# A change to a kernel

A Trainium2 kernel in Tile. Each change is traced through the code before it is run; then its result is given, and at the end why.

## The inputs

From the reference program:

~~~python
D_MODEL = 1024
BATCH = 1
SEQ = 256
DEPTH = 1
DEC_BATCH = 1
DEC_SEQ = 256
PAST_LEN = 128
GRID_W = 64
NA_HEADS = 16
NA_HEAD_DIM = 64
NA_WIDTH = NA_HEADS * NA_HEAD_DIM
WIN_R = 8
WIN_C = 16
QCB = WIN_C
KCB = 2 * WIN_C
NCB = GRID_W // QCB
SSD_EXPAND = 2
D_INNER = SSD_EXPAND * D_MODEL
SSD_HEAD_DIM = 64
SSD_HEADS = D_INNER // SSD_HEAD_DIM
SSD_GROUPS = 8
SSD_STATE = 128
SSD_CONV = 5
SSD_CHUNK = 128
CONV_CH = D_INNER + 2 * SSD_GROUPS * SSD_STATE
MEM_TOKENS = 256
MEM_HEADS = 4
MEM_HEAD_DIM = 256
MEM_WIDTH = MEM_HEADS * MEM_HEAD_DIM
N_BRANCH = 3
D_FF = 2816
IN_SIZES = (NA_WIDTH, NA_WIDTH, NA_WIDTH, MEM_WIDTH, D_INNER, CONV_CH, 2 * SSD_HEADS, N_BRANCH * D_MODEL)
IN_WIDTH = 3 * NA_WIDTH + MEM_WIDTH + D_INNER + CONV_CH + 2 * SSD_HEADS + N_BRANCH * D_MODEL
RMS_EPS = 1e-6
NEG_INF = -1e30
kernel_name = 'hybrid_na_ssd_memory_encoder'
_first_inputs = setup_inputs
_narrow_inputs = setup_inputs
~~~

The reference program's inputs, by name, type and shape:

~~~text
x_prompt: float32 [1, 256, 1024]
x_sample: float32 [1, 256, 1024]
mem_prompt: float32 [1, 256, 1024]
mem_sample: float32 [1, 256, 1024]
ffn1_norm: float32 [1, 1024]
ffn1_w_gate: float32 [1, 1024, 2816]
ffn1_w_up: float32 [1, 1024, 2816]
ffn1_w_down: float32 [1, 2816, 1024]
mix_norm: float32 [1, 1024]
w_in: float32 [1, 1024, 13376]
na_q_norm: float32 [1, 64]
na_k_norm: float32 [1, 64]
na_rpb: float32 [1, 16, 15, 31]
conv_w: float32 [1, 5, 4096]
conv_b: float32 [1, 4096]
dt_bias_f: float32 [1, 32]
dt_bias_b: float32 [1, 32]
a_log_f: float32 [1, 32]
a_log_b: float32 [1, 32]
ssd_d: float32 [1, 32]
ssd_norm: float32 [1, 2048]
mem_norm: float32 [1, 1024]
w_mem_kv: float32 [1, 1024, 2048]
mem_q_norm: float32 [1, 256]
mem_k_norm: float32 [1, 256]
w_br_na: float32 [1, 1024, 1024]
w_br_ssd: float32 [1, 2048, 1024]
w_br_mem: float32 [1, 1024, 1024]
w_out: float32 [1, 1024, 1024]
ffn2_norm: float32 [1, 1024]
ffn2_w_gate: float32 [1, 1024, 2816]
ffn2_w_up: float32 [1, 1024, 2816]
ffn2_w_down: float32 [1, 2816, 1024]
~~~

## The kernel

This version passes the check below. Parts that the changes do not touch are left out, as marked.

~~~python
from collections import deque
import numpy as np
import concourse.bass as bass
from concourse import mybir
F32 = mybir.dt.float32
F32R = mybir.dt.float32r
I32 = mybir.dt.int32
AF = mybir.ActivationFunctionType
ALU = mybir.AluOpType
AX = mybir.AxisListType
PSUM = bass.MemoryType.PSUM
D = 1024
NT = 512
KD = 8
DFF = 2816
CBLOCKS = ((0, 512), (512, 512), (1024, 512), (1536, 512), (2048, 512), (2560, 256))
RING, DEPTH, WARM = 9, 8, 10
PRODUCTS = (1, 2, 5, 6, 3, 7, 4)
BANKS = {1: "A", 2: "D", 5: "C", 6: "A", 3: "C", 7: "A", 4: "A"}
EPS = 1e-6
MAGIC = float(0x5F3759DF)
NEG = -1e30
KEY0 = (0, 8, 24, 32)
STRIP0 = (16, 8, 8, 0)
COL_V, COL_QM, COL_Z, COL_X, COL_B, COL_C, COL_DT, COL_G = (
    2048, 3072, 4096, 6144, 8192, 9216, 10240, 10304)
class Item:
    def __init__(self, src, nk, m, loads, sums=()):
        self.src, self.nk, self.m, self.loads, self.sums = src, nk, m, list(loads), list(sums)
ITEMS = []
def add_item(*args, **kw):
    ITEMS.append(Item(*args, **kw))
    return len(ITEMS) - 1
def plain(mat, k0, nk, col, m):
    n = f"c{len(ITEMS)}"
    return add_item(n, nk, m, [(n, (mat, k0, nk, col, m))])
def seven(p, key, block, nh):
    out = []
    for h in range(nh):
        n = lambda b: f"gu{key}.{h}.{b}"
        blk = lambda b: block(int(b[1]) - 1, int(b[2]) - 1, h)
        loads, src, sums = {1: (["B11"], "B11", []), 2: (["B21"], "B21", []), 5: (["B12"], "B11", [("B11", "B12")]),
                            6: (["B22"], "B11", [("B11", "B22")]), 3: ([], "B22", []), 7: ([], "B12", [("B12", "B22")]),
                            4: (["B21."], "B11", [("B11", "B21.")])}[p]
        _, _, nk, _, m = blk("B11")
        it = add_item(n(src), nk, m, [(n(b), blk(b)) for b in loads], [tuple(n(b) for b in t) for t in sums])
        out.append(("gu", (*key, p, h, nh), [it]))
    return out
def make_plan():
    s = []
    def a(kind, key, mat, col, ks=((0, 8),), m=128):
        s.append((kind, key, [plain(mat, k0, nk, col, m) for k0, nk in ks]))
    def quad(kind, q, mat, col):
        for c in range(4):
            s.append((kind, (q, c), [plain(mat, 2 * c, 2, col, 512)]))
    def ffn(f):
        before = None
        for ci, (c0, w) in enumerate(CBLOCKS + ((DFF, 0),)):
            n, down = w // 256, list(range(4)) if before else []
            def next_down():
                if down:
                    mp = down.pop(0)
                    s.append(("d", (f, ci - 1, mp), [plain(f + "_w_down", before[0], before[1], 256 * mp, 256)]))
            def part(p, ci=ci, c0=c0, w=w, n=n):
                s.extend(seven(p, (f, ci), lambda i, j, h: (f + ("_w_up", "_w_gate")[j], 4 * i + 4 // n * h, 4 // n, c0, w), n))
            if f == "ffn1" and ci == 0:
                for j, mat in enumerate(("_w_up", "_w_gate")):
                    for c in range(4):
                        s.append(("pl", (f, j, c), [plain(f + mat, 2 * c, 2, c0, w)]))
            else:
                for p in PRODUCTS if w else ():
                    if p == 4 and ci == 0:
                        rest = part
                        continue
                    part(p)
                    if p == 1 and ci == 1 and f == "ffn2":
                        rest(4)
                    if p in ((5, 6, 3, 7) if n == 2 else (5, 3, 7, 4)):
                        next_down()
            for _ in range(4):
                next_down()
            before = (c0 // 128, w // 128)
    def gate(br, j):
        a("gate", (br, j), "w_in", COL_G + 1024 * ("na", "ssd", "mem").index(br) + 128 * j)
    def branch(br, j):
        a("br", (br, j), "w_br_" + br, 128 * j, ks=((0, 8), (8, 8)) if br == "ssd" else ((0, 8),))
    ffn("ffn1")
    quad("km", 0, "w_mem_kv", 0)
# ... lines 89 to 104 left out
        for i, (ct, col) in enumerate(((16 + g, COL_B + 128 * g), (24 + g, COL_C + 128 * g), (2 * g, COL_X + 256 * g),
                                       (2 * g + 1, COL_X + 256 * g + 128))):
# ... lines 107 to 120 left out
PLAN = make_plan()
CHUNKS = list(dict.fromkeys(c for it in ITEMS for _, c in it.loads))
OFFS = dict(zip(CHUNKS, np.concatenate([[0], np.cumsum([128 * nk * m for _, _, nk, _, m in CHUNKS])]).tolist()))
WTOTAL = sum(128 * nk * m for _, _, nk, _, m in CHUNKS)
USES, SPLITS = {}, {}
# ... lines 126 to 129 left out
PCOLS = {}
# ... lines 131 to 135 left out
NPAR = _n
NCONST = 128 * 9
KEEP, EARLY, PG, LEND = 6, 4, 54, 4
TEMPS = set("rw e f e2 ca cb xt yq dg jk jn pm pmT nt npT bi st qbd kT nv mq ut mr a2h a2l s1 u2 p5 up sg af sf".split())
class Layer:
    def __init__(self, tc, ctx, aps):
        self.tc, self.nc, self.a = tc, tc.nc, aps
        nc = self.nc
        self.T, self.V, self.S, self.G = nc.tensor, nc.vector, nc.scalar, nc.gpsimd
        pool = lambda name, bufs, **kw: ctx.enter_context(tc.tile_pool(name=name, bufs=bufs, **kw))
# ... lines 146 to 153 left out
        self.dr = pool("dr", 1, space=bass.MemoryType.DRAM)
# ... lines 155 to 163 left out
    def name(self, p):
        self.uid += 1
        return f"{p}{self.uid}"
    def g(self, dt=F32, p="g", shape=(128, 512)):
        pl = self.pt if p in TEMPS else self.pg
        return pl.tile(list(shape), dt, tag="g", name=self.name(p))
    def small(self, n, p="s"):
        return self.ps_.tile([128, n], F32, tag="s%d" % (8 if n <= 8 else 32), name=self.name(p))
    def bank(self, p="m"):
        pl = self.pm if p in ("m", "q", "ac") else self.pd
        return pl.tile([128, 512], F32, tag="m", name=self.name(p))
    def par(self, name, i=0, rows=slice(0, 128)):
        c = PCOLS[name] + i
        return self.params[rows, c:c + 1]
    def link(self, n=1):
        while n and self.chain:
            self.chain.popleft()()
            n -= 1
    def tt(self, out, a, b, op):
        self.V.tensor_tensor(out=out, in0=a, in1=b, op=op)
        self.link()
    def ts(self, out, a, s1, op0, s2=None, op1=None):
        if op1 is None:
            self.V.tensor_scalar(out=out, in0=a, scalar1=s1, scalar2=None, op0=op0)
        else:
            self.V.tensor_scalar(out=out, in0=a, scalar1=s1, scalar2=s2, op0=op0, op1=op1)
        self.link()
    def stt(self, out, a, s, b, op0, op1):
        self.V.scalar_tensor_tensor(out=out, in0=a, scalar=s, in1=b, op0=op0, op1=op1)
        self.link()
    def act(self, out, x, f, **kw):
        self.S.activation(out=out, in_=x, func=f, **kw)
    def sub_hi(self, lo, x, hi):
        self.tt(lo, x, hi.bitcast(F32), ALU.subtract)
    def split_tile(self, x, p):
        hi, lo = self.g(F32R, p + "h"), self.g(F32R, p + "l")
        self.S.copy(hi, x)
        self.sub_hi(lo, x, hi)
        return hi, lo
    def split_gain(self, x, gain, p):
        hi, lo = self.g(F32R, p + "h"), self.g(F32R, p + "l")
        self.act(hi, x, AF.Copy, scale=gain)
        self.stt(lo, x, gain, hi.bitcast(F32), ALU.mult, ALU.subtract)
        return hi, lo
    def rsqrt(self, src, n, inv):
        v, y, t = self.small(n, "v"), self.small(n, "y"), self.small(n, "t")
        V, add = self.V, self.chain.append
        add(lambda: V.tensor_scalar(out=v, in0=src, scalar1=inv, scalar2=EPS, op0=ALU.mult, op1=ALU.add))
        add(lambda: V.tensor_scalar(out=y.bitcast(I32), in0=v.bitcast(I32), scalar1=-0.5, scalar2=MAGIC,
                                    op0=ALU.mult, op1=ALU.add))
        for _ in range(3):
            add(lambda: V.tensor_tensor(out=t, in0=y, in1=y, op=ALU.mult))
            add(lambda: V.scalar_tensor_tensor(out=t, in0=t, scalar=-0.5, in1=v, op0=ALU.mult, op1=ALU.mult))
            add(lambda: V.scalar_tensor_tensor(out=y, in0=t, scalar=1.5, in1=y, op0=ALU.add, op1=ALU.mult))
        return y
    def fetch(self, upto):
        while self.n_made <= min(upto, len(ITEMS) - 1):
            for n, chunk in ITEMS[self.n_made].loads[self.n_part:]:
                if len(self.live) + self.lent >= RING:
                    return
                self.live[n] = t = self.pf.tile([128, 1024], F32, tag="raw", name=self.name("wr"))
                size = chunk[2] * chunk[4]
                src = self.a["w"][OFFS[chunk]:OFFS[chunk] + 128 * size].rearrange("(p n) -> p n", p=128)
                self.nc.sync.dma_start(out=t[:, :size], in_=src)
                self.n_part += 1
            self.n_made, self.n_part = self.n_made + 1, 0
    def drop(self, n):
        self.left[n] -= 1
        if not self.left[n]:
            del self.live[n]
    def sums(self, upto):
        while self.n_sum <= min(upto, len(ITEMS) - 1):
            it = ITEMS[self.n_sum]
            if it.sums:
                self.fetch(self.n_sum)
            for d, x in it.sums:
                assert all(j < self.n_split or j >= self.n_sum for j in SPLITS[d])
                d, v = (self.live[z][:, :it.nk * it.m] for z in (d, x))
                self.tt(d, d, v, ALU.add)
                self.drop(x)
            self.n_sum += 1
    def ahead(self, ci):
        for i in range(self.n_split, min(ci + 3, len(ITEMS))):
# ... lines 247 to 251 left out
            hi = self.pw.tile([128, 1024], F32R, tag="hi", name=self.name("wh"))
            lo = self.pw.tile([128, 1024], F32R, tag="lo", name=self.name("wl"))
            self.S.copy(hi[:, :n], t[:, :n])
            self.tt(lo[:, :n], t[:, :n], hi[:, :n].bitcast(F32), ALU.subtract)
            self.drop(it.src)
            v = lambda z: z[:, :n].rearrange("p (k m) -> p k m", k=it.nk)
            self.split[i] = (v(hi), v(lo))
            self.n_split = i + 1
    def later(self, key, gen, need=()):
        self.queue.append((key, gen, need, self.n_slot))
    def step(self):
        for item in list(self.active) + [None] * self.width:
            if item is None:
# ... lines 265 to 269 left out
                item = self.queue.popleft()
                self.active.append(item)
            try:
                next(item[1])
# ... lines 274 to 276 left out
    def require(self, *keys):
        while not all(k in self.done for k in keys):
            if self.pending:
                self.evacuate()
            self.n_slot += 1
            self.step()
    def evacuate(self):
        p, self.pending = self.pending, []
        for f in p:
            f()
    def run(self):
        self.setup()
        for kind, key, items in PLAN:
# ... lines 290 to 294 left out
            if evac:
                self.pending.append(evac)
            self.step()
            if kind == "gate" and key[0] == "ssd":
                self.step()
            self.n_slot += 1
        self.evacuate()
    def setup(self):
        nc = self.nc
        self.consts = self.pc.tile([128, NCONST], F32, name="consts")
        self.params = self.pc.tile([128, NPAR], F32, name="params")
        dma = nc.sync.dma_start
        self.x = [self.g(p="x") for _ in range(KD)]
        self.warm()
        dma(out=self.params[:, :32], in_=self.a["params"][:, :32])
        for c in range(4):
            for k in (2 * c, 2 * c + 1):
                dma(out=self.x[k], in_=self.a["xT"][:, k, :])
            self.fetch(c)
        dma(out=self.consts[:, :256], in_=self.a["consts"][:, :256])
        self.fetch(6)
        dma(out=self.params[:, 32:], in_=self.a["params"][:, 32:])
        dma(out=self.consts[:, 256:], in_=self.a["consts"][:, 256:])
        c = lambda i, n=1: self.consts[:, 128 * i:128 * (i + n)]
        self.ident, self.ones, self.gele, self.lege = c(0), c(1), c(3, 2), c(6, 2)
        self.tri = (c(2, 2), c(4, 2))
        self.namask = c(8).rearrange("p (n k) -> p n k", n=4)
        self.lots = self.pc.tile([128, 4, 64], F32, name="lots")
        self.half = self.pc.tile([128, 32], F32, name="half")
        self.merged, self.gus = [None] * 8, {}
        self.oraw = {}
        self.o = {}
        self.scr_x = self.dr.tile([KD, 128, NT], F32, name="scr_x")
        self.scr_v = self.dr.tile([NT, D], F32, name="scr_v")
        self.scr_r = self.dr.tile([2, 32, 2, 256], F32, name="scr_r")
        self.scr_o = self.dr.tile([16, 128, NT], F32, name="scr_o")
        self.xs_start("ffn1")
        for k in range(KD):
            if k < 4:
                self.factor_x(1, k, k, 0)
                self.factor_x(0, k, k, 1)
            else:
                self.factor_x(2, k - 4, k, 0)
                self.factor_x(4, k - 4, k, 1)
            if k % 2 and k < 5:
                self.ahead(k // 2 - 2)
        for k in range(4):
            self.later(("X", "ffn1", k), self.t_x(k))
        self.later(("R", "ffn1"), self.t_squares())
        c0 = PCOLS["sn"]
        self.ts(self.half, self.params[:, c0:c0 + 32], 0.5, ALU.mult)
    def warm(self):
        z = self.g(p="af")
        self.G.memset(z, 0.0)
        ps = self.bank("wm")
        for _ in range(WARM):
            self.T.matmul(ps[:, :256], z[:, :128], z[:, :256], start=True, stop=True)
    def xs_start(self, which):
        self.acc, self.gname = None, which
        self.xs = {p: [None, None] for p in (0, *PRODUCTS)}
        self.rf = self.pc.tile([128, 8], F32, name="rf" + which)
    def sq_tile(self, x):
        q = self.g(p="sq")
        self.act(q, x, AF.Square)
        if self.acc is None:
            self.acc = q
        else:
            self.tt(self.acc, self.acc, q, ALU.add)
    def factor(self, p, k):
        if k % 2 == 0:
            n = "a2" if p == 0 else "s"
            self.xs[p][k // 2] = (self.g(F32R, n + "h"), self.g(F32R, n + "l"))
        return (z[:, k % 2 * 256:k % 2 * 256 + 256] for z in self.xs[p][k // 2])
    def factor_x(self, p, k, kt, r):
        hi, lo = self.factor(p, k)
        v, g = self.x[kt][:, 256 * r:256 * r + 256], self.par(self.gname, kt)
        self.act(hi, v, AF.Copy, scale=g)
        self.stt(lo, v, g, hi.bitcast(F32), ALU.mult, ALU.subtract)
    def t_x(self, k):
        gain = lambda k: self.par(self.gname, k)
        half = lambda z: z[:, k % 2 * 256:k % 2 * 256 + 256]
        if k % 2 == 0:
            self.sf = [self.g(p="sf") for _ in range(3)]
        s5, s2, s7 = self.sf
        a1 = self.g(p="af")
        self.act(a1, self.x[k], AF.Copy, scale=gain(k))
        self.stt(half(s5), self.x[k + 4][:, 256:], gain(k + 4), a1[:, 256:], ALU.mult, ALU.subtract)
        self.stt(half(s2), half(s5), -1.0, a1[:, :256], ALU.mult, ALU.subtract)
        self.tt(half(s7), a1[:, :256], a1[:, 256:], ALU.subtract)
        if k % 2 == 0:
            return
# ... lines 386 to 389 left out
        for kk in (k - 1, k):
            v = s2[:, kk % 2 * 256:kk % 2 * 256 + 256]
            self.stt(v, self.x[kk + 4][:, :256], gain(kk + 4), v, ALU.mult, ALU.add)
        hi, lo = self.g(F32R, "sh"), self.g(F32R, "sl")
        self.act(hi, s2, AF.Copy, scale=-1.0)
        self.stt(lo, s2, -1.0, hi.bitcast(F32), ALU.mult, ALU.subtract)
        self.xs[3][k // 2] = (hi, lo)
        self.xs[7][k // 2] = self.split_tile(s7, "s")
    def t_squares(self):
        for k in range(KD):
            self.sq_tile(self.x[k])
            if k % 2:
                yield
        yield from self.t_r(self.acc)
    def t_r(self, acc):
        r = self.rsqrt(self.rows_to_cols(acc)[:, 0:4], 4, 1.0 / D)
        self.link(99)
        self.V.tensor_copy(self.rf[:, :4], r)
        self.ts(self.rf[:, 4:], r, -1.0, ALU.mult)
        self.acc = None
        return
        yield
    def rows_to_cols(self, *accs):
        ps = self.bank("sum")
        for t in range(4):
            for i, acc in enumerate(accs):
                self.T.matmul(ps[:, t:t + 1], acc[:, t * 128:(t + 1) * 128], self.ones[:, 0:1],
                              start=i == 0, stop=i == len(accs) - 1)
        return ps
    def spread(self, col):
        dg = self.g(p="dg")
        for t in range(4):
            self.chain.append(lambda t=t: self.V.tensor_scalar(
                out=dg[:, t * 128:(t + 1) * 128], in0=self.ident, scalar1=col[:, t:t + 1], scalar2=None, op0=ALU.mult))
        return dg
    def spread_mm(self, dg):
        self.link(99)
        ps = self.bank("R")
        for t in range(4):
            s = slice(t * 128, (t + 1) * 128)
            self.T.matmul(ps[:, s], self.ones, dg[:, s], start=True, stop=True)
        return ps
    def t_R(self, acc):
        ps = self.rows_to_cols(acc)
        dg = self.spread(self.rsqrt(ps[:, 0:4], 4, 1.0 / D))
        yield
        ps = self.spread_mm(dg)
        self.R = self.g(p="R")
        self.V.tensor_copy(self.R, ps)
    def unit(self, cis, xs, m=128, bank="m", c0=0, keep=False):
        ps = self.bank(bank)
        n = sum(ITEMS[c].nk for c in cis)
# ... lines 442 to 477 left out
        _, c = key
# ... lines 479 to 519 left out
        def evac():
            for t in range(4):
                if j == 0:
                    o["up", t] = self.g(p="up")
                    self.S.copy(o["up", t], qb[t])
                    continue
                y = o["sg", t // 2, t % 2] = self.g(p="sg")
                self.act(y, qb[t], AF.Silu, scale=self.rf[:, t:t + 1])
                self.stt(y, o.pop(("up", t)), self.rf[:, t:t + 1], y, ALU.mult, ALU.mult)
            if j == 1:
                self.active.append((("h", f, 0), self.t_h(o, 512), (), 0))
        return evac
    def pre_gu(self, key):
        f, ci, p, h, nh = key
        if p == 1 and h == 0:
            if ci == 0:
                self.evacuate()
                self.merged = [None] * 8
            self.gus[ci] = ({}, {})
        self.acc_ps = self.gus[ci][0]
        if p == 5 and h == 0 and ci < 2:
            self.require(*[("X", f, k) for k in range(4)], ("R", f))
# ... lines 542 to 545 left out
        ps = self.product(p, h, nh, cis, w)
# ... lines 547 to 575 left out
    def t_h(self, o, w):
        out = []
        for c in range(w // 128):
            ps = self.bank("hT")
            for r in range(2):
                for t in range(2):
                    self.T.transpose(ps[:, (2 * r + t) * 128:(2 * r + t + 1) * 128],
                                     o["sg", r, t][:, c * 128:(c + 1) * 128], self.ident)
            out.append(self.split_tile(ps, "h"))
            if c % 2 and c < w // 128 - 1:
                yield
        self.h = out
    def pre_d(self, key):
        f, ci, mp = key
        if mp == 0:
            self.require(("h", f, ci))
            if f == "ffn1" and ci == len(CBLOCKS) - 2:
                self.later("mem", self.t_mem())
    def do_d(self, key, cis):
        f, ci, mp = key
        ps = [self.unit(cis, self.h, bank="d", c0=128 * i, keep=i == 0) for i in range(2)]
        end = ci == len(CBLOCKS) - 1
        def evac():
            for i in range(2):
                m = 2 * mp + i
                x = self.x[m]
                self.stt(x, ps[i], 0.5, x, ALU.mult, ALU.add)
                if end and f == "ffn1":
                    self.sq_tile(x)
                    if m == 7:
                        self.later("u", self.t_u(self.acc))
                elif end:
                    self.nc.sync.dma_start(out=self.a["out"][m], in_=x)
        return evac
    def t_mem(self):
# ... lines 611 to 626 left out
        ps = self.rows_to_cols(acc)
        y = self.rsqrt(ps[:, 0:4], 4, 1.0 / D)
        self.link(99)
        self.rm = self.pc.tile([128, 4], F32, name="rm")
        self.V.tensor_copy(self.rm, y)
    def t_u(self, acc):
        yield from self.t_R(acc)
        yield
        self.u = []
        for k in range(KD):
            t = self.g(p="ut")
            self.stt(t, self.x[k], self.par("mix", k), self.R, ALU.mult, ALU.mult)
            self.u.append(self.split_tile(t, "u"))
            self.nc.sync.dma_start(out=self.scr_x[k], in_=self.x[k])
            if k % 2:
                yield
        self.x = None
    def pre_km(self, key):
        self.require("mem")
# ... lines 646 to 650 left out
        def evac():
            raw = []
            for t in range(4):
                r = self.g(p="kr")
                if t % 2:
                    self.act(r, qb[t], AF.Copy, scale=self.rm[:, t:t + 1])
                else:
                    self.ts(r, qb[t], self.rm[:, t:t + 1], ALU.mult)
                raw.append(r)
            self.later(("km", q), self.t_qkm(raw, "mkn", self.o.setdefault("km", {}), q))
# ... lines 661 to 665 left out
        def evac():
            for t in range(4):
                r = self.g(p="vm")
                if t % 2:
                    self.act(r, qb[t], AF.Copy, scale=self.rm[:, t:t + 1])
                else:
                    self.ts(r, qb[t], self.rm[:, t:t + 1], ALU.mult)
                self.o[("vm", key[0], t)] = r
        evac()
    def pre_dt(self, key):
        self.require("u")
    def do_qm(self, key, cis):
# ... lines 678 to 681 left out
        def evac():
            raw = []
            for t in range(4):
                r = self.g(p="qr")
                (self.S.copy if t % 2 else self.V.tensor_copy)(r, qb[t])
                raw.append(r)
            self.later(("qm", q), self.t_qkm(raw, "mqn", self.o.setdefault("qm", {}), q))
            for h in (2 * q, 2 * q + 1):
                for b in range(2):
                    self.later(("am", h, b), self.t_am(h, b), (("qm", q), ("km", q)))
        evac()
    def t_qkm(self, raw, gain, dst, q):
        ss = self.small(8, "ss")
        for t in range(4):
# ... lines 696 to 716 left out
    def t_am(self, h, b):
        qT, kT = self.o["qm"], self.o["km"]
        bs = slice(b * 256, (b + 1) * 256)
        ps = self.bank("am")
# ... lines 721 to 725 left out
        mx, nm, sm, rc = (self.small(2, "mx") for _ in range(4))
        self.V.tensor_reduce(out=mx, in_=ps.rearrange("p (q k) -> p q k", q=2), op=ALU.max, axis=AX.X)
# ... lines 728 to 738 left out
        ps = self.bank("amT")
        for kt in range(2):
            for qt in range(2):
                self.T.transpose(ps[:, kt * 256 + qt * 128:kt * 256 + (qt + 1) * 128],
                                 p[:, qt * 256 + kt * 128:qt * 256 + (kt + 1) * 128], self.ident)
        pT = self.g(p="pmT")
        self.S.copy(pT, ps)
        yield
        ps = self.bank("amo")
        for ct in range(2):
            c0 = (h % 2) * 256 + ct * 128
            for kt in range(2):
                self.T.matmul(ps[:, ct * 256:(ct + 1) * 256], self.o[("vm", h // 2, 2 * b + kt)][:, c0:c0 + 128],
                              pT[:, kt * 256:(kt + 1) * 256], start=kt == 0, stop=kt == 1)
        for ct in range(2):
            k = ("om", 2 * h + ct)
            if k not in self.o:
                self.o[k] = (self.g(F32R, "omh"), self.g(F32R, "oml"))
            hi, lo = self.o[k]
            v = ps[:, ct * 256:(ct + 1) * 256]
            self.S.copy(hi[:, bs], v)
            self.sub_hi(lo[:, bs], v, hi[:, bs])
    def do_v(self, key, cis):
        qb = self.quad(key, cis, self.u)
        if qb is None:
            return None
        q = key[0]
        def evac():
            for t in range(4):
                r = self.g(p="vr")
                (self.S.copy if t % 2 else self.V.tensor_copy)(r, qb[t])
                self.nc.sync.dma_start(out=self.scr_v[t * 128:(t + 1) * 128, q * 512:(q + 1) * 512], in_=r)
        evac()
    def do_q(self, key, cis, which="q"):
# ... lines 773 to 776 left out
        def evac():
            raw = []
            for t in range(4):
                r = self.g(p=which + "r")
                (self.S.copy if t % 2 else self.V.tensor_copy)(r, qb[t])
                raw.append(r)
            self.o[(which, q)] = raw
            self.later((which, q), self.t_qkn(raw))
            if which == "k":
                for pr in range(4 * q, 4 * q + 4):
                    self.later(("na", pr), self.t_na(pr), (("q", q), ("k", q)))
        evac()
    def do_k(self, key, cis):
        return self.do_q(key, cis, "k")
    def t_qkn(self, raw):
        ss = self.small(32, "ns")
        for t in range(4):
            j = self.g(p="jn")
            self.act(j, raw[t], AF.Square)
            self.V.tensor_reduce(out=ss[:, 8 * t:8 * t + 8], in_=j.rearrange("p (h d) -> p h d", h=8), op=ALU.add, axis=AX.X)
        r = self.rsqrt(ss, 32, 1.0 / 64)
        yield
        self.link(99)
        for t in range(4):
            v = raw[t].rearrange("p (h d) -> p h d", h=8)
            self.tt(v, v, r[:, 8 * t:8 * t + 8].unsqueeze(2).to_broadcast([128, 8, 64]), ALU.mult)
    def t_na(self, pr):
        V, S, T = self.V, self.S, self.T
        hf, lp = divmod(pr, 4)
        vt = [self.g(p="nv").rearrange("p (n c) -> p n c", n=4) for _ in range(2)]
        sv = self.scr_v
        for b in range(2):
            for n in range(4):
                src = bass.AP(sv.tensor, sv.offset + (b * 256 + KEY0[n]) * D + pr * 128, [[64 * D, 4], [D, 32], [1, 128]])
                self.nc.sync.dma_start(out=vt[b][:, n, :], in_=src)
        st = self.g(p="st")
        self.nc.sync.dma_start(out=st[:, :192], in_=self.a["strip"][pr])
        qbd = [self.g(p="qbd") for _ in range(2)]
        for z in qbd:
            self.G.memset(z, 0.0)
        cs = slice(lp * 128, (lp + 1) * 128)
        ps = self.bank("qT")
        for t in range(4):
            T.transpose(ps[:, t * 128:(t + 1) * 128], self.o[("q", hf)][t][:, cs], self.ident)
        pv = ps.rearrange("p (b r n c) -> p b n r c", b=2, r=4, n=4)
        for b in range(2):
            qv = qbd[b].rearrange("p (n h r c) -> p n h r c", n=4, h=2, r=4)
            for h in range(2):
                rows = slice(64 * h, 64 * h + 64)
                self.ts(qv[rows, :, h, :, :], pv[rows, b], self.par("qn", 0, rows), ALU.mult)
        yield
        ps = self.bank("kT")
        for t in range(4):
            T.transpose(ps[:, t * 128:(t + 1) * 128], self.o[("k", hf)][t][:, cs], self.ident)
        kT = self.g(p="kT")
        self.act(kT, ps, AF.Copy, scale=self.par("kn"))
        bias = self.g(p="bi")
        bv = bias.rearrange("p (n r k) -> p n r k", n=4, r=4)
        sv4 = st[:, :192].rearrange("p (r k) -> p r k", r=4)
        for n in range(4):
            self.tt(bv[:, n], sv4[:, :, STRIP0[n]:STRIP0[n] + 32],
                    self.namask[:, n:n + 1, :].to_broadcast([128, 4, 32]), ALU.add)
        yield
        if pr < LEND:
            self.lent += 1
            on = self.pf.tile([128, 1024], F32R, tag="raw", name=self.name("on"))
            hi, lo = on[:, :512], on[:, 512:]
        else:
            hi, lo = self.g(F32R, "onh"), self.g(F32R, "onl")
        self.o[("on", pr)] = (hi, lo)
        for b in range(2):
            ps = self.bank("ns")
            q4 = qbd[b].rearrange("p (n q) -> p n q", n=4)
            kv = kT[:, b * 256:(b + 1) * 256].rearrange("p (r k) -> p r k", r=4)
            for n in range(4):
                T.matmul(ps[:, n * 128:(n + 1) * 128].rearrange("p (r k) -> p r k", r=4), q4[:, n, :],
                         kv[:, :, KEY0[n]:KEY0[n] + 32], start=True, stop=True)
            t_ = self.g(p="nt")
            self.stt(t_, ps, 0.125, bias, ALU.mult, ALU.add)
            mx, sm, rc = (self.small(4, "nm") for _ in range(3))
            V.tensor_reduce(out=mx, in_=t_.rearrange("p (n k) -> p n k", n=4), op=ALU.max, axis=AX.X, negate=True)
            for n in range(4):
                v = t_[:, n * 128:(n + 1) * 128]
                self.act(v, v, AF.Exp, bias=mx[:, n:n + 1], accum_out=sm[:, n:n + 1])
            yield
            V.reciprocal(rc, sm)
            for n in range(4):
                v = t_[:, n * 128:(n + 1) * 128]
                self.ts(v, v, rc[:, n:n + 1], ALU.mult)
            yield
            ps = self.bank("nT")
            for n in range(4):
                T.transpose(ps[:, n * 128:(n + 1) * 128], t_[:, n * 128:(n + 1) * 128], self.ident)
            pT = self.g(p="npT")
            S.copy(pT, ps)
            yield
            ps = self.bank("no")
            for n in range(4):
                T.matmul(ps[:, n * 128:(n + 1) * 128], vt[b][:, n, :], pT[:, n * 128:(n + 1) * 128], start=True, stop=True)
            for h in range(2):
                rows = slice(64 * h, 64 * h + 64)
                ov = ps[rows].rearrange("p (n h q) -> p n h q", n=4, h=2)[:, :, h, :].rearrange("p n (r c) -> p n r c", r=4)
                dst = lambda z: z[rows, b * 256:(b + 1) * 256].rearrange("p (r n c) -> p n r c", r=4, n=4)
                S.copy(dst(hi), ov)
                self.tt(dst(lo), ov, dst(hi).bitcast(F32), ALU.subtract)
            if b == 0:
                yield
    def do_gate(self, key, cis):
        br, j = key
        if key == ("ssd", 0):
            self.os, self.width = {}, 4
            for g in range(EARLY):
                self.later(("os", g), self.t_os(g), (("ssd", g),))
        ps = self.unit(cis, self.u)
        def evac():
            t = self.g(p="tg")
            self.act(t, ps, AF.Tanh, scale=0.5)
            self.o[("gate", br, j)] = t
        return evac
    def pre_br(self, key):
        br, j = key
        if j:
            return
        if br == "mem":
            self.require(*[("am", h, b) for h in range(4) for b in range(2)])
            self.xo = [self.o.pop(("om", k)) for k in range(8)]
        elif br == "na":
            self.require(*[("na", p) for p in range(8)])
            self.xo = [self.o.pop(("on", k)) for k in range(8)]
        else:
            self.evacuate()
            self.u = None
# ... lines 909 to 912 left out
    def do_br(self, key, cis):
        br, j = key
        if key == ("ssd", 4):
            self.x = []
            for k in range(KD):
                t = self.g(p="x2")
                self.nc.sync.dma_start(out=t, in_=self.scr_x[k])
                self.x.append(t)
        ps = self.unit(cis, self.xo)
        def evac():
            t = self.o.pop(("gate", br, j))
            if br == "mem":
                self.merged[j] = self.g(p="mg")
                self.stt(self.merged[j], t, 1.0, ps, ALU.add, ALU.mult)
                return
            self.stt(t, t, 1.0, ps, ALU.add, ALU.mult)
            m = self.merged[j]
            self.tt(m, m, t, ALU.add)
            if key == ("na", 7):
                self.lent = 0
# ... lines 933 to 935 left out
    def pre_wo(self, m):
        if m == 0:
            self.evacuate()
            self.xo = self.os = None
            self.xs_start("ffn2")
    def do_wo(self, m, cis):
        ps = self.unit(cis, self.merged)
        def evac():
            self.stt(self.x[m], ps, 0.5, self.x[m], ALU.mult, ALU.add)
            if m < 4:
                self.factor_x(1, m, m, 0)
            else:
                self.factor_x(2, m - 4, m, 0)
                self.later(("X", "ffn2", m - 4), self.t_x(m - 4))
                self.factor_x(4, m - 4, m, 1)
            self.sq_tile(self.x[m])
            if m == 7:
                self.later(("R", "ffn2"), self.t_r(self.acc))
        return evac
    def do_dt(self, key, cis):
        ps = self.unit(cis, self.u, m=64)
        def evac():
            self.later("dt", self.t_dt(ps))
        return evac
    def t_dt(self, ps):
        V, S, T = self.V, self.S, self.T
# ... lines 962 to 984 left out
        ps = self.bank("dtT")
# ... lines 986 to 989 left out
        tk = self.pc.tile([128, 4, 128], F32, name="tokd")
# ... lines 991 to 1005 left out
        ps = self.bank("loc")
        pv = ps[:, :256].rearrange("p (t c) -> p t c", t=4)
# ... lines 1008 to 1014 left out
        ps = self.unit(cis, self.u)
# ... lines 1016 to 1032 left out
    def do_z(self, key, cis):
        g, i = key
        ps = self.unit(cis, self.u)
        def evac():
            t = self.g(p="zt")
            self.act(t, ps, AF.Tanh, scale=0.5)
            self.stt(t, t, 1.0, ps, ALU.add, ALU.mult)
            self.o[("z", g, i)] = t
        return evac
    def rows(self, g, i, b, hp):
        t = self.g(p="rw")
        sr = self.scr_r
        src = bass.AP(sr.tensor, sr.offset + (b * 32 + 4 * g + 2 * i + hp) * 512, [[0, 128], [1, 512]])
        self.nc.sync.dma_start(out=t, in_=src)
        return t.rearrange("p (d l) -> p d l", d=2)
    def t_ssd(self, g):
        V, S, T = self.V, self.S, self.T
        order = [(0, 0), (0, 1), (1, 0), (1, 1)]
        heads = [(i, b, hp) for i, b in order for hp in range(2)]
        rw = {n: self.rows(g, *heads[n]) for n in range(2)}
# ... lines 1053 to 1055 left out
        for i in range(2):
# ... lines 1057 to 1060 left out
            x = self.g(p="xt")
            S.copy(x, ps)
            xt.append(x)
        yield
        ca, cb = [], self.g(p="cb").rearrange("p (b c l) -> p b c l", b=2, c=2)
        two = lambda m: m.rearrange("p (c l) -> p c l", c=2)
        for b in range(2):
            ps = self.bank("CB")
            for st in range(2):
                T.matmul(ps[:, st * 256:(st + 1) * 256], bm[:, b * 256 + st * 128:b * 256 + (st + 1) * 128],
                         cm[:, b * 256:(b + 1) * 256], start=True, stop=True)
            pv = ps.rearrange("p (k l) -> p k l", k=4)
            c = self.g(p="ca").rearrange("p (k l) -> p k l", k=4)
            self.stt(c[:, 0:4:3, :], pv[:, 0:4:3, :], 0.125, two(self.lege), ALU.mult, ALU.mult)
            self.stt(cb[:, b], pv[:, 0:4:3, :], 0.125, two(self.gele), ALU.mult, ALU.mult)
            self.act(c[:, 1:3, :], pv[:, 1:3, :], AF.Copy, scale=0.125)
            ca.append(c)
        yield
        e2s = {}
        def first(r, i, b, hp):
            if hp == 0:
                e2s[i, b] = self.g(p="e2").rearrange("p (h k l) -> p h k l", h=2, k=2)
            e2 = e2s[i, b] if hp == 0 else e2s.pop((i, b))
            h = 4 * g + 2 * i + hp
            t0, t1 = 2 * b, 2 * b + 1
            dt = lambda t, d: self.tok[:, t, 32 * d + h:32 * d + h + 1]
            lc = lambda t, d: self.lots[:, t, 32 * d + h:32 * d + h + 1]
            e = self.g(p="e").rearrange("p (k l) -> p k l", k=4)
            rf, rb = r[:, 0, :], r[:, 1, :]
            neg = lambda out, x, bias: self.act(out, x, AF.Relu, scale=-1.0, bias=bias)
            neg(e[:, 0:2], rf, lc(t0, 0))
            neg(e[:, 2:4], rb, lc(t1, 1))
            neg(e2[:, hp, 0], rb[:, :128], lc(t0, 1))
            neg(e2[:, hp, 1], rf[:, 128:], lc(t1, 0))
            self.act(e, e, AF.Exp, scale=-1.0)
            self.act(e2[:, hp], e2[:, hp], AF.Exp, scale=-1.0)
            ops = ((e[:, 0:2], dt(t0, 0), ca[b][:, 0:2]), (e[:, 2:4], dt(t1, 1), ca[b][:, 2:4]),
                   (e2[:, hp, 0], dt(t0, 1), cb[:, b, 0]), (e2[:, hp, 1], dt(t1, 0), cb[:, b, 1]))
            return e, e2[:, hp], ops
        def second(e, e2, ops):
            for x, d, c in ops:
                self.stt(x, x, d, c, ALU.mult, ALU.mult)
            self.tt(e[:, 0:4:3], e[:, 0:4:3], e2, ALU.add)
        ws, y = {}, []
        yb = None
        for n in range(10):
            if n < 6:
                rw[n + 2] = self.rows(g, *heads[n + 2])
            if n >= 3 and n % 2:
                i, b, _ = heads[n - 3]
                w = [ws.pop(n - 3), ws.pop(n - 2)]
                if b == 0:
                    yb = self.bank("y")
                for st in range(2):
                    for hp in range(2):
                        T.matmul(yb[64 * hp:64 * hp + 64, b * 256:(b + 1) * 256],
                                 xt[i][:, (2 * b + st) * 128 + 64 * hp:(2 * b + st) * 128 + 64 * hp + 64],
                                 w[hp][0][:, 2 * st:2 * st + 2, :], start=st == 0, stop=st == 1)
            if 1 <= n < 9:
                second(*ws[n - 1])
            if n < 8:
                ws[n] = first(rw.pop(n), *heads[n])
            if n in (5, 9):
                v = xs[i]
                c = 16 + 2 * g + i
                self.stt(v, v, self.half[:, c:c + 1], yb, ALU.mult, ALU.add)
                self.tt(v, v, self.o.pop(("z", g, i)), ALU.mult)
                q = self.g(p="yq")
                self.act(q, v, AF.Square)
                y.append(q)
            yield
        self.tt(y[0], y[0], y[1], ALU.add)
        ps = self.rows_to_cols(y[0])
        dg = self.spread(self.rsqrt(ps[:, 0:4], 4, 1.0 / 1024))
        yield
        ps = self.spread_mm(dg)
        for i in range(2):
            v = xs[i]
            self.stt(v, v, self.half[:, 2 * g + i:2 * g + i + 1], ps, ALU.mult, ALU.mult)
            if g < KEEP:
                self.nc.sync.dma_start(out=self.scr_o[2 * g + i], in_=v)
            else:
                self.oraw[2 * g + i] = v
    def t_os(self, g):
        for k in (2 * g, 2 * g + 1):
            t = self.oraw.pop(k, None)
            if t is None:
                t = self.g(p="or")
                self.nc.sync.dma_start(out=t, in_=self.scr_o[k])
            self.os[k] = self.split_tile(t, "os")
        return
        yield
def layer_kernel(tc, aps):
    from contextlib import ExitStack
    with ExitStack() as ctx:
        lay = Layer(tc, ctx, aps)
        if True:
            lay.run()
def layout(inp):
    f = lambda n: np.asarray(inp[n], dtype=np.float32)
    mats = {n: f(n)[0] for n in ("ffn1_w_gate", "ffn1_w_up", "ffn1_w_down", "w_in", "w_mem_kv", "w_br_na", "w_br_ssd",
                                 "w_br_mem", "w_out", "ffn2_w_gate", "ffn2_w_up", "ffn2_w_down")}
    w = np.empty((WTOTAL,), np.float32)
    for (mat, k0, nk, col, m), o0 in OFFS.items():
        blk = mats[mat][k0 * 128:(k0 + nk) * 128, col:col + m].reshape(nk, 128, m)
        w[o0:o0 + 128 * nk * m].reshape(128, nk, m)[:] = blk.transpose(1, 0, 2)
    def chan(a, b):
        t = np.concatenate([f(a)[0], f(b)[0]], axis=0).T
        return np.ascontiguousarray(t.reshape(KD, 128, NT).transpose(1, 0, 2))
    p = np.zeros((128, NPAR), np.float32)
    def put(name, arr):
        p[:arr.shape[0], PCOLS[name]:PCOLS[name] + arr.shape[1]] = arr
    cols = lambda v: v.reshape(-1, 128).T
    put("ffn1", cols(f("ffn1_norm")[0]))
    put("mix", cols(f("mix_norm")[0]))
    put("mem", cols(f("mem_norm")[0]))
    put("ffn2", cols(f("ffn2_norm")[0]))
    put("cw", f("conv_w")[0].reshape(5, 32, 128).transpose(2, 1, 0).reshape(128, 160))
    put("cb", cols(f("conv_b")[0]))
    put("qn", np.tile(f("na_q_norm")[0], 2)[:, None])
    put("kn", np.tile(f("na_k_norm")[0], 2)[:, None])
    put("mqn", cols(f("mem_q_norm")[0]))
    put("mkn", cols(f("mem_k_norm")[0]))
    put("sn", cols(f("ssd_norm")[0]))
    put("dd", cols(np.repeat(f("ssd_d")[0], 64)))
    put("dtb", np.concatenate([f("dt_bias_f")[0], f("dt_bias_b")[0]])[:, None])
    put("al", np.concatenate([f("a_log_f")[0], f("a_log_b")[0]])[:, None])
    i = np.arange(128)
    c = np.zeros((128, NCONST), np.float32)
    j, l = i[:, None], i[None]
    tri = [j == l, np.ones((128, 128)), -1.0 * (j > l), j >= l, j <= l, -1.0 * (j < l), j <= l, j >= l]
    for k, t in enumerate(tri):
        c[:, 128 * k:128 * (k + 1)] = t
    n, kc = np.arange(4), np.arange(32)
    qcol = n[None, :] * 16 + (i % 16)[:, None]
    kcol = np.array(KEY0)[:, None] + kc[None]
    start = np.clip(qcol - 8, 0, 48)
    ok = (kcol[None] >= start[:, :, None]) & (kcol[None] < start[:, :, None] + 16)
    c[:, 1024:1152] = np.where(ok, 0.0, NEG).reshape(128, 128)
    rpb = f("na_rpb")[0]
    h = i // 64
    r = i // 16 % 4
    rel = np.clip(np.arange(48)[None] - (i % 16)[:, None] - 1, 0, 30)
    row = np.arange(4)[None] - r[:, None] + 7
    strip = np.stack([rpb[(2 * pr + h)[:, None, None], row[:, :, None], rel[:, None, :]] for pr in range(8)])
    return {"w": w, "xT": chan("x_prompt", "x_sample"), "memT": chan("mem_prompt", "mem_sample"), "params": p,
            "consts": c, "strip": np.ascontiguousarray(strip.reshape(8, 128, 192))}
def build(arrays):
    import concourse.bacc as bacc
    import concourse.tile as tile
    nc = bacc.Bacc("TRN2", target_bir_lowering=False, num_devices=1, dynamic_dma_scratch_size=1024)
    aps = {n: nc.dram_tensor("in_" + n, a.shape, F32, kind="ExternalInput").ap() for n, a in arrays.items()}
    aps["out"] = nc.dram_tensor("out_0", (KD, 128, NT), F32, kind="ExternalOutput").ap()
    with tile.TileContext(nc) as tc:
        layer_kernel(tc, aps)
    return nc
def kernel(**inputs):
    from concourse.bass_utils import run_bass_kernel_spmd as run
    arrays = layout(inputs)
    nc = build(arrays)
    r = run(nc, [{"in_" + n: a for n, a in arrays.items()}], core_ids=[0])
    y = np.asarray(r.results[0]["out_0"]).reshape(D, NT)
    t = np.ascontiguousarray(y.T)
    return t[None, :256].copy(), t[None, 256:].copy()
~~~

## The check

Each version is built for the chip and then run in the instruction-level simulator with its race detector on. The run must end, and the outputs must be finite and agree with the reference within bounds. A version can fail by a data race, a semaphore race, a deadlock, NaN or inf, wrong values, a read of memory that it has not written, or a refusal by the build. The simulator fills memory that was never written with NaN and refuses most reads of bytes that still belong to an earlier tile. Tile gives a tile its slot at its first write; tiles of one tag take their slots in the order in which the code first writes them, while other ready work may be reordered; a deadlock over slots is found when the kernel is built.

## Change 1, to the kernel above

~~~diff
--- before.py
+++ after.py
@@ -14,7 +14,7 @@
 KD = 8
 DFF = 2816
 CBLOCKS = ((0, 512), (512, 512), (1024, 512), (1536, 512), (2048, 512), (2560, 256))
-RING, DEPTH, WARM = 9, 8, 10
+RING, DEPTH, WARM = 9, 8, 18
 PRODUCTS = (1, 2, 5, 6, 3, 7, 4)
 BANKS = {1: "A", 2: "D", 5: "C", 6: "A", 3: "C", 7: "A", 4: "A"}
 EPS = 1e-6
@@ -327,6 +327,7 @@
         self.scr_x = self.dr.tile([KD, 128, NT], F32, name="scr_x")
         self.scr_v = self.dr.tile([NT, D], F32, name="scr_v")
         self.scr_r = self.dr.tile([2, 32, 2, 256], F32, name="scr_r")
+        self.scr_n = self.dr.tile([8, 4, 128], F32, name="scr_n")
         self.scr_o = self.dr.tile([16, 128, NT], F32, name="scr_o")
         self.xs_start("ffn1")
         for k in range(KD):
@@ -346,6 +347,7 @@
     def warm(self):
         z = self.g(p="af")
         self.G.memset(z, 0.0)
+        self.act(z[:, :1], z[:, 1:2], AF.Copy)
         ps = self.bank("wm")
         for _ in range(WARM):
             self.T.matmul(ps[:, :256], z[:, :128], z[:, :256], start=True, stop=True)
@@ -810,20 +812,15 @@
                 src = bass.AP(sv.tensor, sv.offset + (b * 256 + KEY0[n]) * D + pr * 128, [[64 * D, 4], [D, 32], [1, 128]])
                 self.nc.sync.dma_start(out=vt[b][:, n, :], in_=src)
         st = self.g(p="st")
-        self.nc.sync.dma_start(out=st[:, :192], in_=self.a["strip"][pr])
-        qbd = [self.g(p="qbd") for _ in range(2)]
-        for z in qbd:
-            self.G.memset(z, 0.0)
+        self.nc.sync.dma_start(out=st[:, :384].rearrange("p (g k) -> p g k", g=2), in_=self.a["strip"][pr].rearrange("g p k -> p g k"))
         cs = slice(lp * 128, (lp + 1) * 128)
         ps = self.bank("qT")
         for t in range(4):
             T.transpose(ps[:, t * 128:(t + 1) * 128], self.o[("q", hf)][t][:, cs], self.ident)
         pv = ps.rearrange("p (b r n c) -> p b n r c", b=2, r=4, n=4)
+        qT = self.g(p="qbd")
         for b in range(2):
-            qv = qbd[b].rearrange("p (n h r c) -> p n h r c", n=4, h=2, r=4)
-            for h in range(2):
-                rows = slice(64 * h, 64 * h + 64)
-                self.ts(qv[rows, :, h, :, :], pv[rows, b], self.par("qn", 0, rows), ALU.mult)
+            self.ts(qT[:, b * 256:(b + 1) * 256].rearrange("p (n r c) -> p n r c", n=4, r=4), pv[:, b], self.par("qn"), ALU.mult)
         yield
         ps = self.bank("kT")
         for t in range(4):
@@ -832,9 +829,9 @@
         self.act(kT, ps, AF.Copy, scale=self.par("kn"))
         bias = self.g(p="bi")
         bv = bias.rearrange("p (n r k) -> p n r k", n=4, r=4)
-        sv4 = st[:, :192].rearrange("p (r k) -> p r k", r=4)
+        sv4 = st[:, :384].rearrange("p (g r k) -> p g r k", g=2, r=4)
         for n in range(4):
-            self.tt(bv[:, n], sv4[:, :, STRIP0[n]:STRIP0[n] + 32],
+            self.tt(bv[:, n], sv4[:, n % 2, :, STRIP0[n]:STRIP0[n] + 32],
                     self.namask[:, n:n + 1, :].to_broadcast([128, 4, 32]), ALU.add)
         yield
         if pr < LEND:
@@ -846,11 +843,12 @@
         self.o[("on", pr)] = (hi, lo)
         for b in range(2):
             ps = self.bank("ns")
-            q4 = qbd[b].rearrange("p (n q) -> p n q", n=4)
             kv = kT[:, b * 256:(b + 1) * 256].rearrange("p (r k) -> p r k", r=4)
-            for n in range(4):
-                T.matmul(ps[:, n * 128:(n + 1) * 128].rearrange("p (r k) -> p r k", r=4), q4[:, n, :],
-                         kv[:, :, KEY0[n]:KEY0[n] + 32], start=True, stop=True)
+            for n, h in ((0, 0), (0, 1), (1, 1), (1, 0), (2, 0), (2, 1), (3, 1), (3, 0)):
+                g, rows = (n + h) % 2, slice(64 * h, 64 * h + 64)
+                T.matmul(ps[64 * g:64 * g + 64, n * 128:(n + 1) * 128].rearrange("p (r k) -> p r k", r=4),
+                         qT[rows, b * 256 + n * 64:b * 256 + n * 64 + 64], kv[rows, :, KEY0[n]:KEY0[n] + 32],
+                         start=True, stop=True)
             t_ = self.g(p="nt")
             self.stt(t_, ps, 0.125, bias, ALU.mult, ALU.add)
             mx, sm, rc = (self.small(4, "nm") for _ in range(3))
@@ -872,13 +870,14 @@
             yield
             ps = self.bank("no")
             for n in range(4):
-                T.matmul(ps[:, n * 128:(n + 1) * 128], vt[b][:, n, :], pT[:, n * 128:(n + 1) * 128], start=True, stop=True)
-            for h in range(2):
-                rows = slice(64 * h, 64 * h + 64)
-                ov = ps[rows].rearrange("p (n h q) -> p n h q", n=4, h=2)[:, :, h, :].rearrange("p n (r c) -> p n r c", r=4)
-                dst = lambda z: z[rows, b * 256:(b + 1) * 256].rearrange("p (r n c) -> p n r c", r=4, n=4)
-                S.copy(dst(hi), ov)
-                self.tt(dst(lo), ov, dst(hi).bitcast(F32), ALU.subtract)
+                for h in range(2):
+                    c0 = n * 128 + (n + h) % 2 * 64
+                    T.matmul(ps[64 * h:64 * h + 64, n * 64:(n + 1) * 64], vt[b][:, n, 64 * h:64 * h + 64], pT[:, c0:c0 + 64],
+                             start=True, stop=True)
+            ov = ps[:, :256].rearrange("p (n r c) -> p n r c", n=4, r=4)
+            dst = lambda z: z[:, b * 256:(b + 1) * 256].rearrange("p (r n c) -> p n r c", r=4, n=4)
+            S.copy(dst(hi), ov)
+            self.tt(dst(lo), ov, dst(hi).bitcast(F32), ALU.subtract)
             if b == 0:
                 yield
     def do_gate(self, key, cis):
@@ -1130,10 +1129,20 @@
                 y.append(q)
             yield
         self.tt(y[0], y[0], y[1], ALU.add)
-        ps = self.rows_to_cols(y[0])
-        dg = self.spread(self.rsqrt(ps[:, 0:4], 4, 1.0 / 1024))
-        yield
-        ps = self.spread_mm(dg)
+        r = self.rsqrt(self.rows_to_cols(y[0])[:, 0:4], 4, 1.0 / 1024)
+        if g < KEEP:
+            yield
+            self.link(99)
+            self.nc.sync.dma_start(out=self.scr_n[g].rearrange("t p -> p t"), in_=r)
+            ps = self.g(p="rw")
+            sn = self.scr_n
+            self.nc.sync.dma_start(out=ps, in_=bass.AP(sn.tensor, sn.offset + g * 512, [[0, 128], [1, 512]]))
+            yield
+            yield
+        else:
+            dg = self.spread(r)
+            yield
+            ps = self.spread_mm(dg)
         for i in range(2):
             v = xs[i]
             self.stt(v, v, self.half[:, 2 * g + i:2 * g + i + 1], ps, ALU.mult, ALU.mult)
@@ -1202,9 +1211,10 @@
     r = i // 16 % 4
     rel = np.clip(np.arange(48)[None] - (i % 16)[:, None] - 1, 0, 30)
     row = np.arange(4)[None] - r[:, None] + 7
-    strip = np.stack([rpb[(2 * pr + h)[:, None, None], row[:, :, None], rel[:, None, :]] for pr in range(8)])
+    strip = np.stack([rpb[(2 * pr + (h + g) % 2)[:, None, None], row[:, :, None], rel[:, None, :]]
+                      for pr in range(8) for g in range(2)])
     return {"w": w, "xT": chan("x_prompt", "x_sample"), "memT": chan("mem_prompt", "mem_sample"), "params": p,
-            "consts": c, "strip": np.ascontiguousarray(strip.reshape(8, 128, 192))}
+            "consts": c, "strip": np.ascontiguousarray(strip.reshape(8, 2, 128, 192))}
 def build(arrays):
     import concourse.bacc as bacc
     import concourse.tile as tile
~~~

### Trace

1. Hunks in order.
- `WARM` 10 → 18: more warm-up matmuls into bank "wm".
- New DRAM tile `scr_n` [8, 4, 128].
- `warm`: a ScalarE copy inside `z`.
- `t_na` strip load widened to 384 columns; the two zeroed `qbd` tiles and their memsets replaced by one `qT`, tag "g", pool `pt`.
- Bias reads `sv4[:, n % 2]`.
- Scores: eight 64-row matmuls into bank "ns", operands at partition 0 or 64.
- Output: eight matmuls into bank "no", columns 0..255, one copy and one subtract.
- `t_ssd`, g < 6: `r` goes through `scr_n` and returns broadcast in an "rw" tile; two more yields.
- `layout`: strip becomes [8, 2, 128, 192].

2. `warm`. `self.act(z[:, :1], z[:, 1:2], AF.Copy)` reads column 1, written by `memset(z, 0.0)`, and writes 0 to column 0. Tile orders memset, copy and matmuls through `z`. All 18 matmuls have `start=True`, so each overwrites. Nothing to follow.

3. Strip and bias. The load gives `st[p, g*192 + k] = strip[pr, g, p, k]`; 384 ≤ 512 columns, all written before `sv4` reads them. `STRIP0` at most 16, so the slice ends at 48, the width of k (192/4). In `layout`, the stack runs pr outer, g inner, matching the reshape to (8, 2, ...). Partition half G = p // 64, variant g, holds head (G + g) % 2. Block n uses variant n % 2, so half G of block n gets the bias of head (G + n) % 2. `namask` depends on `i % 16` only.

4. `qT`. `pv[:, b]` is [128, n, r, c]; the output view is [128, 4, 4, 16] over 256 columns. b = 0, 1 write all 512 columns. Partitions 0..63 are head 0's channels, 64..127 head 1's; `par("qn")` is tiled twice over 128 rows. With the memsets goes the wait of the `ts` on GpSimd; no zero is needed, since `qT` is fully written and each score matmul contracts only one head's 64 rows. One tile replaces two in `pt`, so slot demand falls there.

5. Score values. `g, rows = (n + h) % 2, slice(64 * h, 64 * h + 64)`:
- (0,0): rows 0..63 → partitions 0..63, columns 0..127.
- (0,1): rows 64..127 → partitions 64..127, columns 0..127.
- (1,1): rows 64..127 → partitions 0..63, columns 128..255.
- (1,0): rows 0..63 → partitions 64..127, columns 128..255.
- (2,0): rows 0..63 → partitions 0..63, columns 256..383.
- (2,1), (3,1), (3,0) repeat the pattern; the last is rows 0..63 → partitions 64..127, columns 384..511.
Half g of block n holds head h = (g + n) % 2, as the bias of step 3 does. The stationary slice `b*256 + n*64` is 64 queries (r, c). All 128 × 512 elements are written once. Each `start=True` clears bits, not data, and nothing accumulates. The values are right if the writes are ordered.

6. Score ordering. Do writes from different row tiles meet in one bank × quadrant? Operands starting at partition 0 and at 64 are different row tiles: the Trainium skill, "TensorE: Matmul & The Clock Gate", says the row position follows the operands' start partition and that such matmuls run concurrently, starting a few ns apart. All eight matmuls write the one tile `ps = self.bank("ns")`, [128, 512] fp32, 2 KiB per partition, one bank. The Trainium skill, "PSUM — Partial Sum Buffer", says different row tiles cannot use one bank at the same time, that software must synchronize them, and that two such writes of one tiling mode into one bank × quadrant raise the collision error.
Neighbours in issue order, as (row tile, quadrants):
m1 (0, Q0-1), m2 (64, Q2-3), m3 (64, Q0-1), m4 (0, Q2-3), m5 (0, Q0-1), m6 (64, Q2-3), m7 (64, Q0-1), m8 (0, Q2-3).
Adjacent pairs differ in quadrant or share a row tile; the order was chosen for that. Pairs two apart do not: m1 and m3 are row tiles 0 and 64, both on Q0-1; m2 and m4 are row tiles 64 and 0, both on Q2-3; likewise m3/m5, m4/m6, m5/m7, m6/m8.
What orders m1 before m3? Their columns are disjoint, and Tile gives two TensorE instructions queue order only, with no semaphore; matmuls start and end in program order, which does not make m1 finish before m3 starts. Does m2 separate them? m2 runs in another row tile and column tile than m1, so it starts beside m1. m3 shares rows with m2 but occupies columns 0..63 of the array, where m2 has 64..127, so it is a third distinct array tile. m1..m4 fill the four 64×64 tiles, and tiles composed of row and column run together. No wait stands between them. The pair m1/m3 is an unordered cross-row-tile write to one bank × quadrant, on the first `t_na`, b = 0. The old code contracted over all 128 rows, a single row tile, and had no such pair.

7. Output matmuls. `pT[:, n*128 + q]` is the transpose of block n, so columns `n*128 + G*64` hold half G; `c0 = n*128 + (n + h) % 2 * 64` selects head h: n=0,h=1 → 64; n=1,h=0 → 192; n=3,h=1 → 384. Both operands span 128 partitions, one row tile; the outputs are column tiles on disjoint partitions, which may share a bank. Columns 0..255 are all written on both halves, and `ov` reads only `ps[:, :256]`. Partition 64h+d is channel d of head h, as before. `self.tt(dst(lo), ov, dst(hi)...)` has one PSUM input. Sound.

8. `scr_n` round trip. `r` is a [128, 4] small tile whose writers sit in `self.chain`; `self.link(99)` issues them before the store. The store writes `scr_n[g, t, p] = r[p, t]`, offset g*512 + t*128 + p, 512 one-element descriptors, far under 65,535 per engine. The load reads offset g*512, 512 elements, step 0 over partitions: g = 0 reads 0..511, g = 5 reads 2560..3071 of 4096, each just written. Column t*128 + p is the token order that `spread_mm` produced. The hand-built pattern names `sn.tensor`, the tile stored to, so Tile's read-after-write tracking has both accesses on one tensor. Slices 6 and 7 are never written or read.

9. Slots. The new "rw" tile in `pt` lives over two yields. The pool sizes are in the part of `__init__` left out, so the count cannot be formed. For g ≥ 6 the order rsqrt, spread, yield, `spread_mm` is unchanged.

10. Weighing. Indices, bias heads and coverage agree in steps 3 to 5, 7 and 8. A slot deadlock from step 9 is possible but has no printed support. The fault that the printed lines do show is step 6: row tiles 0 and 64 write the same quadrants of bank "ns" with only queue order between them, in every `t_na`. The interleaved order would save the run only if separation by one matmul counted as ordering. The forecast is a PSUM bank conflict, reported as a data race.

Verdict before the run: it fails with a data race (chance of passing: 35 in 100).

### Result

The version failed with a data race.

~~~text
PsumBankConflict: PSUM bank conflict (core 0): PE WRITE(ns1055_5387) and the earlier PE WRITE(ns1055_5387) both use PSUM bank 7, partitions 0-31, and nothing orders them: the earlier instruction is PE instruction #2967 and engine PE is only synchronized with PE instructions through #2934. PSUM collision: two Tensor Engine matmuls from different row tiles (stationary operands at SBUF partitions 0 and 64, tiling mode 64x64) write the same PSUM bank quadrant (partitions 0-63 and 0-63) without ordering. The PE array runs different row tiles of one tiling mode concurrently; on trn2 this is NRT error 1004 (PSUM_COLLISION) at 4 or more fp32 columns per matmul and silently wrong sums at 1-2 columns.
Prior Instruction I-5388 :  PE Matmult wait:S[DVE_49]>=663 out=[dt.float32@ns1055_5387_set:[[512, 64], [1, 128]]] in=[dt.float32@kT1039_5317_set:[[512, 64], [64, 4], [1, 32]], dt.float32@qbd1024_5239_set:[[512, 64], [1, 64]]] start_tensor_calc=True stop_tensor_calc=True tile_size=(64, 64) tile_position=(0, 0) 
Current Instruction I-5390 :  PE Matmult out=[dt.float32@ns1055_5387_set+128:[[512, 64], [1, 128]]] in=[dt.float32@kT1039_5317_set+32776:[[512, 64], [64, 4], [1, 32]], dt.float32@qbd1024_5239_set+32832:[[512, 64], [1, 64]]] start_tensor_calc=True stop_tensor_calc=True tile_size=(64, 64) tile_position=(64, 0) 
~~~

## Trying a fix

Step 6 found this: I-5388 and I-5390 are its m1 and m3, array positions (0, 0) and (64, 0), overlapping in bank 7. `g, rows = (n + h) % 2, ...` swaps the halves, so a repair must fix one row tile per quadrant: `g = h`, with bias and `c0` following.

~~~diff
--- before.py
+++ after.py
@@ -832,5 +832,5 @@
         sv4 = st[:, :384].rearrange("p (g r k) -> p g r k", g=2, r=4)
         for n in range(4):
-            self.tt(bv[:, n], sv4[:, n % 2, :, STRIP0[n]:STRIP0[n] + 32],
+            self.tt(bv[:, n], sv4[:, 0, :, STRIP0[n]:STRIP0[n] + 32],
                     self.namask[:, n:n + 1, :].to_broadcast([128, 4, 32]), ALU.add)
         yield
@@ -846,5 +846,5 @@
             kv = kT[:, b * 256:(b + 1) * 256].rearrange("p (r k) -> p r k", r=4)
             for n, h in ((0, 0), (0, 1), (1, 1), (1, 0), (2, 0), (2, 1), (3, 1), (3, 0)):
-                g, rows = (n + h) % 2, slice(64 * h, 64 * h + 64)
+                g, rows = h, slice(64 * h, 64 * h + 64)
                 T.matmul(ps[64 * g:64 * g + 64, n * 128:(n + 1) * 128].rearrange("p (r k) -> p r k", r=4),
                          qT[rows, b * 256 + n * 64:b * 256 + n * 64 + 64], kv[rows, :, KEY0[n]:KEY0[n] + 32],
@@ -872,5 +872,5 @@
             for n in range(4):
                 for h in range(2):
-                    c0 = n * 128 + (n + h) % 2 * 64
+                    c0 = n * 128 + h * 64
                     T.matmul(ps[64 * h:64 * h + 64, n * 64:(n + 1) * 64], vt[b][:, n, 64 * h:64 * h + 64], pT[:, c0:c0 + 64],
                              start=True, stop=True)
~~~

Row tile 0 now writes only partitions 0-63 and row tile 64 only 64-127; the message objected to a shared quadrant, not to the pair m1/m2 across quadrants. Half h of every block holds head h, matching strip variant 0 and `c0`; variant 1 is loaded but unread. No tile or bank is added. The remaining risk is a fault hidden until now, chiefly in the `scr_n` round trip or its "rw" slot; slot deadlocks would already have shown at build. Chance of passing: 86 in 100.

The patched version passed the check.

The run passed, so the conflict is gone and the outputs agree; the patched version was not run on a chip. The patch cures the fault: each quadrant of "ns" now has one row tile. The try said that a repair must fix one row tile per quadrant, which is too strict: separate banks for the two row tiles, or a wait between them, would also meet the rule. It gives up the head swap, and with it two of the four 64×64 array tiles. The second strip variant in `layout` and its half of the `st` load remain, unread, and could go. The `scr_n` hunk passed only together with the rest.

## Why change 1 failed

The rule is in the message and in the Trainium skill, "PSUM — Partial Sum Buffer", which agree: two row tiles of one tiling mode must not write one bank × quadrant unsynchronized, and doing so gives error 1004 from 4 fp32 columns up. The same page also quotes the vendor's guide, which forbids different row tiles the same bank at the same time and names no quadrant. The patched version still lets row tiles 0 and 64 write different quadrants of one bank unordered; the check accepts that, and separate banks or a wait would satisfy the vendor's wording too. These outputs have 128 columns, so by that rule a chip would raise error 1004 (not run). The original kernel contracted the zero-padded `qbd` over 128 rows, a single row tile.

The trace in hindsight. Step 6 decided it, and the run of the patched version bears it out.

Step 9 rested on pool sizes left out; the failing version built and ran as far as the conflict, which settles the slot deadlock, since that is found at the build. Step 8 assumed that Tile tracks the hand-built `scr_n` pattern; the patch leaves those lines alone, and the patched version passes with them under the race detector. Step 10's doubt closes: one matmul in between is not ordering. "The first `t_na`" is likely, as the message gives no `pr`. The outputs of the patched version agree with the reference, which supports the indexing of steps 3, 5 and 7 that it keeps; the swapped placement of heads was never run to a comparison. The trace named no second fault, and none appeared.

To carry over. When a matmul is split so that its operands start at different SBUF partitions, list (row tile, bank, quadrant) for every matmul of the group and compare all pairs, not only neighbours. Two row tiles of one tiling mode on one bank × quadrant need separate banks, separate quadrants, or a wait or an explicit drain between them.
